# A change to a kernel

A Trainium2 kernel in raw Bass for eight cores. Each change is traced through the code before it is run; then its result is given, and at the end why.

## The reference

~~~python
import math
import jax, jax.numpy as jnp
from jax import lax
import numpy as np
D_MODEL = 1024
BATCH = 8
SEQ = 2048
DEPTH = 4
DEC_BATCH = 128
DEC_SEQ = 8
PAST_LEN = 16384
PAGE_SIZE = 128
N_MIXERS = 2
POOL_WINDOWS = (2, 4, 8, 16)
POOL_GROUPS = len(POOL_WINDOWS)
POOL_GW = D_MODEL // POOL_GROUPS
POOL_MAXW = max(POOL_WINDOWS)
POOL_BUF = POOL_MAXW - 1
GLA_HEADS = 4
GLA_DK = D_MODEL // 2
GLA_DV = D_MODEL
GLA_DKH = GLA_DK // GLA_HEADS
GLA_DVH = GLA_DV // GLA_HEADS
GLA_GATE_RANK = 16
GLA_GATE_TEMP = 16.0
GLA_CHUNK = 32
GLA_IN = 2 * GLA_DK + 2 * GLA_DV + GLA_GATE_RANK
D_FF = ((8 * D_MODEL + 3 * 256 - 1) // (3 * 256)) * 256
N_POOL_LAYERS = (DEPTH + 1) // 2
N_GLA_LAYERS = DEPTH // 2
EPS = 1e-6
kernel_name = "pool_gla_hybrid_decoder_step"
def rmsnorm(x, g):
    xf = x.astype(jnp.float32)
    y = xf * lax.rsqrt(jnp.mean(xf * xf, axis=-1, keepdims=True) + EPS)
    return y.astype(x.dtype) * g
def swiglu(h, w1, w3, w2):
    return (jax.nn.silu(h @ w1) * (h @ w3)) @ w2
def pool_mixer(u, ctx, pos, w_pool, scale):
    B, T, D = u.shape
    ext = jnp.concatenate([jnp.zeros((B, 1, D), u.dtype), ctx.astype(u.dtype), u], axis=1)
    cs = jnp.cumsum(ext.astype(jnp.float32), axis=1)
    lag = jnp.concatenate(
        [cs[:, POOL_MAXW - w:POOL_MAXW - w + T, g * POOL_GW:(g + 1) * POOL_GW]
         for g, w in enumerate(POOL_WINDOWS)], axis=-1)
    sums = (cs[:, POOL_MAXW:] - lag).reshape(B, T, POOL_GROUPS, POOL_GW)
    wins = jnp.array(POOL_WINDOWS, dtype=jnp.int32)
    counts = jnp.minimum(pos[:, None] + 1, wins[None, :]).astype(jnp.float32)
    pooled = sums / counts[None, :, :, None]
    diff = (pooled - u.astype(jnp.float32).reshape(B, T, POOL_GROUPS, POOL_GW)).astype(u.dtype)
    y = jnp.einsum('btgc,gcd->btgd', diff, w_pool).reshape(B, T, D) * scale
    new_ctx = ext[:, -POOL_BUF:]
    return y, new_ctx
def gla_recurrence(q, k, v, log_a, S0):
    B, T, H, _ = q.shape
    C = min(GLA_CHUNK, T)
    n = -(-T // C)
    pad = n * C - T
    def prep(t):
        t = jnp.pad(t.astype(jnp.float32), ((0, 0), (0, pad), (0, 0), (0, 0)))
        return t.reshape(B, n, C, H, t.shape[-1]).transpose(1, 0, 3, 2, 4)
    qs, ks, vs, gs = prep(q), prep(k), prep(v), prep(log_a)
    mask = jnp.tril(jnp.ones((C, C), dtype=bool))[:, :, None]
    def step(S, inp):
        qc, kc, vc, gc = inp
        b = jnp.cumsum(gc, axis=2)
        diff = b[:, :, :, None, :] - b[:, :, None, :, :]
        decay = jnp.exp(jnp.where(mask, diff, -jnp.inf))
        A = jnp.einsum('bhid,bhjd,bhijd->bhij', qc, kc, decay)
        o = jnp.einsum('bhij,bhjv->bhiv', A, vc) + jnp.einsum('bhid,bhdv->bhiv', qc * jnp.exp(b), S)
        b_last = b[:, :, -1:, :]
        S_new = jnp.exp(b_last[:, :, 0, :, None]) * S + jnp.einsum('bhjd,bhjv->bhdv', kc * jnp.exp(b_last - b), vc)
        return S_new, o
    S_fin, os_ = lax.scan(step, S0.astype(jnp.float32), (qs, ks, vs, gs))
    o = os_.transpose(1, 0, 3, 2, 4).reshape(B, n * C, H, -1)[:, :T]
    return o, S_fin
def gla_mixer(u, S0, w_in, w_a2, b_a, norm_w, w_o):
    B, T, _ = u.shape
    proj = u @ w_in
    q = proj[..., :GLA_DK].reshape(B, T, GLA_HEADS, GLA_DKH) * (GLA_DKH ** -0.5)
    k = proj[..., GLA_DK:2 * GLA_DK].reshape(B, T, GLA_HEADS, GLA_DKH)
    v = proj[..., 2 * GLA_DK:2 * GLA_DK + GLA_DV].reshape(B, T, GLA_HEADS, GLA_DVH)
    r = proj[..., 2 * GLA_DK + GLA_DV:2 * GLA_DK + 2 * GLA_DV]
    a_low = proj[..., 2 * GLA_DK + 2 * GLA_DV:]
    log_a = (jax.nn.log_sigmoid((a_low @ w_a2 + b_a).astype(jnp.float32)) / GLA_GATE_TEMP)
    log_a = log_a.reshape(B, T, GLA_HEADS, GLA_DKH)
    o, S = gla_recurrence(q, k, v, log_a, S0)
    o = o * lax.rsqrt(jnp.mean(o * o, axis=-1, keepdims=True) + EPS)
    o = o.astype(u.dtype) * norm_w.reshape(GLA_HEADS, GLA_DVH)
    o = o.reshape(B, T, GLA_DV) * jax.nn.silu(r)
    return o @ w_o, S.astype(S0.dtype)
def trunk(x, pool_ctx, gla_S, pos, norm_mix, norm_ffn, norm_final, pool_w, pool_scale,
          gla_w_in, gla_w_a2, gla_b_a, gla_norm, gla_w_o, ffn_w1, ffn_w3, ffn_w2):
    new_pool, new_gla = [], []
    for i in range(DEPTH):
        h = rmsnorm(x, norm_mix[i])
        j = i // N_MIXERS
        if i % N_MIXERS == 0:
            y, c = pool_mixer(h, pool_ctx[j], pos, pool_w[j], pool_scale[j])
            new_pool.append(c)
        else:
            y, S = gla_mixer(h, gla_S[j], gla_w_in[j], gla_w_a2[j], gla_b_a[j], gla_norm[j], gla_w_o[j])
            new_gla.append(S)
        x = x + y
        x = x + swiglu(rmsnorm(x, norm_ffn[i]), ffn_w1[i], ffn_w3[i], ffn_w2[i])
    return rmsnorm(x, norm_final), jnp.stack(new_pool), jnp.stack(new_gla)
def setup_inputs(seed: int = 0) -> dict:
    key = jax.random.key(seed)
    ks = jax.random.split(key, 20)
    f32 = jnp.float32
    nrm = lambda k, shape, s: jax.random.normal(k, shape, f32) * s
    return {
        "x_prompt": nrm(ks[0], (BATCH, SEQ, D_MODEL), 1.0),
        "x_sample": nrm(ks[1], (DEC_BATCH, DEC_SEQ, D_MODEL), 1.0),
        "state_pool": nrm(ks[2], (N_POOL_LAYERS, DEC_BATCH, POOL_BUF, D_MODEL), 1.0),
        "state_gla": nrm(ks[3], (N_GLA_LAYERS, DEC_BATCH, GLA_HEADS, GLA_DKH, GLA_DVH), 0.3),
        "norm_mix": 1.0 + nrm(ks[4], (DEPTH, D_MODEL), 0.02),
        "norm_ffn": 1.0 + nrm(ks[5], (DEPTH, D_MODEL), 0.02),
        "norm_final": 1.0 + nrm(ks[6], (D_MODEL,), 0.02),
        "pool_w": nrm(ks[7], (N_POOL_LAYERS, POOL_GROUPS, POOL_GW, POOL_GW), POOL_GW ** -0.5),
        "pool_scale": 1.0 + nrm(ks[8], (N_POOL_LAYERS, D_MODEL), 0.1),
        "gla_w_in": nrm(ks[9], (N_GLA_LAYERS, D_MODEL, GLA_IN), D_MODEL ** -0.5),
        "gla_w_a2": nrm(ks[10], (N_GLA_LAYERS, GLA_GATE_RANK, GLA_DK), GLA_GATE_RANK ** -0.5),
        "gla_b_a": nrm(ks[11], (N_GLA_LAYERS, GLA_DK), 0.1),
        "gla_norm": 1.0 + nrm(ks[12], (N_GLA_LAYERS, GLA_DV), 0.02),
        "gla_w_o": nrm(ks[13], (N_GLA_LAYERS, GLA_DV, D_MODEL), GLA_DV ** -0.5),
        "ffn_w1": nrm(ks[14], (DEPTH, D_MODEL, D_FF), D_MODEL ** -0.5),
        "ffn_w3": nrm(ks[15], (DEPTH, D_MODEL, D_FF), D_MODEL ** -0.5),
        "ffn_w2": nrm(ks[16], (DEPTH, D_FF, D_MODEL), D_FF ** -0.5),
    }
def reference(x_prompt, x_sample, state_pool, state_gla, norm_mix, norm_ffn, norm_final, pool_w, pool_scale,
              gla_w_in, gla_w_a2, gla_b_a, gla_norm, gla_w_o, ffn_w1, ffn_w3, ffn_w2):
    B, T = x_prompt.shape[0], x_prompt.shape[1]
    Bs, Ts = x_sample.shape[0], x_sample.shape[1]
    pos_prompt = jnp.arange(T, dtype=jnp.int32)
    pos_sample = PAST_LEN + jnp.arange(Ts, dtype=jnp.int32)
    pool0 = jnp.zeros((N_POOL_LAYERS, B, POOL_BUF, D_MODEL), x_prompt.dtype)
    gla0 = jnp.zeros((N_GLA_LAYERS, B, GLA_HEADS, GLA_DKH, GLA_DVH), jnp.float32)
    y_prompt, new_pool_prompt, new_gla_prompt = trunk(
        x_prompt, pool0, gla0, pos_prompt, norm_mix, norm_ffn, norm_final, pool_w, pool_scale,
        gla_w_in, gla_w_a2, gla_b_a, gla_norm, gla_w_o, ffn_w1, ffn_w3, ffn_w2)
    y_sample, new_pool_sample, new_gla_sample = trunk(
        x_sample, state_pool, state_gla, pos_sample, norm_mix, norm_ffn, norm_final, pool_w, pool_scale,
        gla_w_in, gla_w_a2, gla_b_a, gla_norm, gla_w_o, ffn_w1, ffn_w3, ffn_w2)
    return (y_prompt, y_sample, new_pool_prompt, new_gla_prompt, new_pool_sample, new_gla_sample)
~~~

## The kernel

This version passes the check below. Parts that the changes do not touch are left out, as marked.

~~~python
import contextlib
import collections
import numpy as np
import concourse.bass as bass
import concourse.mybir as mybir
from concourse.bass_utils import run_bass_kernel_spmd
F32 = mybir.dt.float32
BF16 = mybir.dt.bfloat16
AF = mybir.ActivationFunctionType
ALU = mybir.AluOpType
D = 1024
NC8 = 8
NCH = 8
# ... lines 14 to 16 left out
NT = SEQ + NSS * TS
# ... lines 18 to 21 left out
STS = [(0, 512), (512, 512), (1024, 512), (1536, 512), (2048, 128)]
SAMPLE = 4
# ... lines 24 to 27 left out
V_MIX = 0
# ... lines 29 to 33 left out
C_ID = 0
# ... lines 35 to 37 left out
C_IC = 400
NCONST = 460
# ... lines 40 to 42 left out
class Prog:
# ... lines 44 to 51 left out
        self.at = {e: 0.0 for e in self.ENGS}
# ... lines 53 to 57 left out
    def regions(ap):
# ... lines 59 to 77 left out
        if inner_s != 1 or nouter > 64:
            hi = f0 + sum((c - 1) * abs(s) for s, c in free) + 1
# ... lines 80 to 86 left out
        return ap.tensor.name.startswith("ps")
# ... lines 88 to 95 left out
        for lo, hi in ranges:
# ... lines 97 to 113 left out
    def add(self, eng, fn, reads=(), writes=(), is_dma=False, extra=(), took=0.3):
# ... lines 115 to 203 left out
    def finalize(self, nc, stack):
# ... lines 205 to 242 left out
        for ins in allins:
# ... lines 244 to 259 left out
            for k, (sem, val, d) in need_d.items():
# ... lines 261 to 263 left out
                ins.waits.append((sem, val))
# ... lines 265 to 268 left out
            for d in sorted(need_e.values(), key=lambda x: -x.uid):
                if known[d.eng] >= d.semval:
                    continue
                ins.waits.append((self.esem[d.eng], d.semval))
# ... lines 273 to 301 left out
class Step:
    __slots__ = ("fn", "need", "give", "urgent", "lane", "seq", "cells")
    def __init__(self, fn, need=(), give=(), urgent=False, lane=0):
        self.fn = fn
        self.urgent = urgent
        self.need = tuple(need)
        self.give = tuple(give)
        self.lane = lane
        self.seq = None
        self.cells = None
# ... lines 312 to 322 left out
class Ring:
# ... lines 324 to 334 left out
    def pump(self, most=None):
# ... lines 336 to 338 left out
        while most != 0 and self.free and self.todo:
            s = self.free.popleft()
            key, load = self.todo.popleft()
            self.held[key] = (s, load(s))
            most = most - 1 if most is not None else None
    def view(self, key):
        if self.still and key not in self.held:
            load = [f for k, f in self.todo if k == key][0]
# ... lines 347 to 351 left out
    def done(self, key):
        if self.still:
            return
        s, _ = self.held.pop(key)
# ... lines 356 to 360 left out
        for _ in range(k):
# ... lines 362 to 371 left out
def merge(P, banks, rings, counts, main, groups, slack, behind):
# ... lines 373 to 408 left out
    while True:
# ... lines 410 to 423 left out
        if heads:
# ... lines 425 to 429 left out
            if pick is None:
# ... lines 431 to 435 left out
                if cand:
                    t, _, s = min(cand)
# ... lines 438 to 446 left out
def build_program():
# ... lines 448 to 474 left out
    with stack:
        def sb(name, shape, dt):
            return stack.enter_context(nc.sbuf_tensor(name, list(shape), dt))
        xT = sb("xT", [128, NCH, NT], F32)
        hT = sb("hT", [128, NCH, NT], BF16)
# ... lines 480 to 485 left out
        cst = sb("cst", [128, NCONST], F32)
        smk = sb("smk", [128, NSCAN], BF16)
        idb = sb("idb", [128, 128], BF16)
# ... lines 489 to 498 left out
        class Area:
            def __init__(self, at):
                self.at = at
            def take(self, nbytes):
                r = self.at
                self.at += (nbytes + 127) // 128 * 128
                assert self.at <= ARENA_BYTES, self.at
                return r
            def f(self, n):
                o = self.take(4 * n)
                return arena[:, o // 4: o // 4 + n]
            def b(self, n):
                o = self.take(2 * n)
                return arena_b[:, o // 2: o // 2 + n]
# ... lines 513 to 519 left out
        def mm(out, lhsT, rhs, start=True, stop=True):
            k = many(rhs) * (4 if rhs.dtype == F32 else 1)
            return P.add("pe", lambda e: e.matmul(out, lhsT, rhs, start=start, stop=stop),
                         reads=[lhsT, rhs], writes=[out], took=max(k, 128) / 2400.0 + 0.003)
# ... lines 524 to 539 left out
        def tt(eng, out, in0, in1, op):
            return P.add(eng, lambda e: e.tensor_tensor(out, in0, in1, op), reads=[in0, in1], writes=[out],
                         took=dve_us(many(out)))
# ... lines 543 to 546 left out
        def stt(out, in0, scalar, in1, op0, op1):
            reads = [in0, in1] + ([] if isinstance(scalar, (int, float)) else [scalar])
            return P.add("dve", lambda e: e.scalar_tensor_tensor(out, in0, scalar, in1, op0, op1),
                         reads=reads, writes=[out], took=dve_us(many(out)) + 0.03)
        def scan(out, data0, data1, initial, op0, op1):
            reads = [data0, data1] + ([] if isinstance(initial, (int, float)) else [initial])
            return P.add("dve", lambda e: e.tensor_tensor_scan(out, data0, data1, initial, op0, op1),
                         reads=reads, writes=[out], took=dve_us(2 * many(out)))
        def cp(eng, out, in_):
            if eng == "act":
                return act(out, in_, AF.Copy)
            return P.add(eng, lambda e: e.tensor_copy(out, in_), reads=[in_], writes=[out], took=dve_us(many(out)))
        def memset(eng, out, val):
            return P.add(eng, lambda e: e.memset(out, val), writes=[out], took=dve_us(many(out)))
# ... lines 561 to 566 left out
        def vcol(base, idx):
            return vecs[:, base + idx: base + idx + 1]
# ... lines 569 to 572 left out
        ident = cst[:, C_ID:C_ID + 128]
# ... lines 574 to 586 left out
        def plan_ffn(p, l):
# ... lines 588 to 591 left out
            def rows(c0, g, m):
                def load(s):
                    v = s[:, 0:g * 256].rearrange("p (k n) -> p k n", k=g)
                    dma("pool", v, w2[l][c0 * 128:(c0 + g) * 128, m * 128:(m + 2) * 128]
                        .rearrange("(k p) n -> p k n", p=128))
                    return v
                return load
            def wide(c0, i):
                def load(s):
                    v = s.rearrange("p (k n) -> p k n", k=2)
                    dma("pool", v, w2[l][(c0 + 2 * i) * 128:(c0 + 2 * i + 2) * 128, :]
                        .rearrange("(k p) n -> p k n", p=128))
                    return v
# ... lines 605 to 615 left out
        def plan_gla(p, j):
            wi = w_in[j].rearrange("(k p) n -> p k n", p=128)
            def qk(h):
                def load(s):
                    v = s.rearrange("p (a k n) -> p a k n", a=2, k=8)
                    for a in range(2):
                        dma("pool", v[:, a], wi[:, :, a * 512 + h * 128:a * 512 + (h + 1) * 128])
                    return v
                return load
            def vr(h, base):
                def load(s):
                    v = s.rearrange("p (k n) -> p k n", k=8)
                    dma("pool", v, wi[:, :, base + h * 256:base + (h + 1) * 256])
                    return v
                return load
            def wo(h):
                def load(s):
                    v = s.rearrange("p (k n) -> p k n", k=2)
                    dma("pool", v, w_o[j][h * 256:(h + 1) * 256, :].rearrange("(k p) n -> p k n", p=128))
                    return v
                return load
# ... lines 637 to 641 left out
        def plan_pool(j):
            def load(s):
                v = s.rearrange("p (g k n) -> p g k n", g=4, k=2)
                dma("pool", v, pool_w[j].rearrange("g (k p) n -> p g k n", p=128))
                return v
            gring.plan(("pw", j), load)
        rsn = Count()
        counts = [rsn]
        def norm_stat_steps(t, got, need=(), lane=0):
            t0, n = STS[t]
            def sq(c):
                act(hT[:, c:c + 2, t0:t0 + n], xT[:, c:c + 2, t0:t0 + n], AF.Square, scale=1.0 / 32.0)
            def ones(cs):
                for c in cs:
                    mm(got["b"][:, 0:n], onesb[:, :], hT[:, c, t0:t0 + n], start=(c == 0), stop=(c == NCH - 1))
            def s2():
                got["b"] = banks.get()
                ones(range(0, 4))
            def s3():
                ones(range(4, 8))
                rs = rstd[rsn.next() % 2 if lane == 0 else lane % 2]
                act(rs[:, 0:n], got["b"][:, 0:n], AF.Ln, bias=EPS)
                act(rs[:, 0:n], rs[:, 0:n], AF.Exp, scale=-0.5)
                banks.put(got["b"])
                got["rs"] = rs
            return [Step(lambda c=c: sq(c), [("xm",) + k[1:] + (c + 1,) for k in need], lane=lane) for c in (0, 2, 4, 6)] + [
                Step(s2, lane=lane), Step(s3, lane=lane)]
        def weave(body, tail):
            at = len(body) - 4
            out = body[:at + 2]
            for i in range(2):
                out += [tail[i], body[at + 2 + i]]
            return out + tail[2:]
        def norm_steps(t, gbase, need=(), give=(), lane=0):
            t0, n = STS[t]
            got = {"rs": rstd[0]}
            def apply(cs):
                for c in cs:
                    stt(hT[:, c, t0:t0 + n], xT[:, c, t0:t0 + n], vcol(gbase, c), got["rs"][:, 0:n],
                        ALU.mult, ALU.mult)
            return norm_stat_steps(t, got, need, lane) + [
                Step(lambda: apply(range(0, 4)), urgent=True, lane=lane),
                Step(lambda: apply(range(4, 8)), give=give, urgent=True, lane=lane)]
        def ffn_steps(p, l, half, tanh):
            tiles = HALVES[half]
            steps = []
            nth = Count()
            counts.append(nth)
            def ab(bi, c0, pr, jj, t, last):
                t0, n = STS[t]
                j = 2 * pr + jj
                cs = slice(jj * 128, (jj + 1) * 128)
                st = {}
                def s1():
                    W1 = fring.view((p, bi, "w1", pr))
                    a = st["a"] = banks.get()
                    for k in range(NCH):
                        mm(a[:, 0:n], W1[:, k, cs], hT[:, k, t0:t0 + n], start=(k == 0), stop=(k == NCH - 1))
                    th = st["th"] = fth[nth.next() % 2]
                    if tanh:
                        act(th[:, 0:n], a[:, 0:n], AF.Tanh, scale=0.5)
                    else:
                        act(th[:, 0:n], a[:, 0:n], AF.Silu)
                        banks.put(a)
                    if last:
                        fring.done((p, bi, "w1", pr))
                def s2():
                    W3 = fring.view((p, bi, "w3", pr))
                    b = banks.get()
                    th = st["th"]
                    if tanh:
                        stt(th[:, 0:n], th[:, 0:n], 1.0, st["a"][:, 0:n], ALU.add, ALU.mult)
                        banks.put(st["a"])
                    for k in range(NCH):
                        mm(b[:, 0:n], W3[:, k, cs], hT[:, k, t0:t0 + n], start=(k == 0), stop=(k == NCH - 1))
                    tt("dve", gb[:, j, HCOL[t]:HCOL[t] + n], th[:, 0:n], b[:, 0:n], ALU.mult)
                    banks.put(b)
                    if last:
                        fring.done((p, bi, "w3", pr))
                need = [("fn", l, t)] if bi == 0 and j == 0 else []
                return [Step(s1, need), Step(s2)]
            def yy(bi, g, m, t, last, give):
                t0, n = STS[t]
                wide = p == 8 and bi == 3
                def s():
                    py = banks.get()
                    ms = slice((m % 2) * 128, (m % 2 + 1) * 128)
                    for j in range(g):
# ... lines 730 to 733 left out
                        mm(py[:, 0:n], wt, gb[:, j, HCOL[t]:HCOL[t] + n], start=(j == 0), stop=(j == g - 1))
                    x = xT[:, m, t0:t0 + n]
                    if tanh:
                        stt(x, py[:, 0:n], 0.5, x, ALU.mult, ALU.add)
                    else:
                        tt("dve", x, py[:, 0:n], x, ALU.add)
                    banks.put(py)
                    if last and wide:
                        if m == NCH - 1:
# ... lines 743 to 746 left out
                return Step(s, give=give)
            blocks = blocks_of(p)
            for bi, (c0, g) in enumerate(blocks):
                final = bi == len(blocks) - 1
                abs_ = {(pr, t): [x for jj in range(2) for x in ab(bi, c0, pr, jj, t, t == tiles[-1] and jj == 1)]
                        for pr in range(g // 2) for t in tiles}
                ys = {(m, t): yy(bi, g, m, t, t == tiles[-1] and (m % 2 == 1),
                                 ([("xm", l, t, m)] + [("x", l, t)] * (m == NCH - 1)) if final else ())
                      for m in range(NCH) for t in tiles}
                if p == 8 and final:
                    for t in tiles:
                        for pr in range(g // 2):
                            steps += abs_[pr, t]
                        steps += [ys[m, t] for m in range(NCH)]
                    continue
                if p == 1 and bi == 0:
                    for t in (0, 1):
                        for pr in range(g // 2):
                            steps += abs_[pr, t]
                        steps += [ys[m, t] for m in range(NCH)]
                    for pr in range(g // 2):
                        steps += abs_[pr, SAMPLE]
                    steps += [ys[m, SAMPLE] for m in range(NCH)]
                    continue
                if bi == 0:
                    order = [(pr, t) for t in tiles for pr in range(g // 2)]
                else:
                    order = [(pr, t) for pr in range(g // 2) for t in tiles]
                for o_ in order:
                    steps += abs_[o_]
                if final:
                    steps += [ys[m, t] for t in tiles for m in range(NCH)]
                else:
# ... lines 780 to 839 stand in the diff
            def grp(g):
                def s():
                    PW = gring.view(("pw", j))
                    for m in range(2):
                        pb = banks.get()
                        for k in range(2):
                            mm(pb[:, 0:n], PW[:, g, k, m * 128:(m + 1) * 128], hT[:, 2 * g + k, t0:t0 + n],
                               start=(k == 0), stop=(k == 1))
                        c = 2 * g + m
                        stt(xT[:, c, t0:t0 + n], pb[:, 0:n], vcol(V_PSC + j * 8, c), xT[:, c, t0:t0 + n],
                            ALU.mult, ALU.add)
                        banks.put(pb)
                return s
            return [Step(grp(g)) for g in range(4)]
        ebn = Count()
        counts.append(ebn)
        def pool_prompt_steps(l, si, need=()):
            j = l // 2
            t0, n = STS[si]
            got = {}
            def chunk(c):
                def s():
# ... lines 862 to 892 stand in the diff
            si = SAMPLE
            t0, n = STS[si]
            got = {}
            ES = ESF[:, 16:384].rearrange("p (b n) -> p b n", b=16)
            SW3 = SWN[:, :].rearrange("p (b n) -> p b n", b=16)
            def s0():
                for part, (r0, nr) in enumerate([(0, 128), (128, 112)]):
                    dma("sp", STG[part][0:nr, :], sp_in[j].rearrange("b r d -> (b r) d")[r0:r0 + nr, :])
                dma("sp", nps[j][:, 0:7, :], sp_in[j][:, 8:15, :])
                memset("dve", ESF[:, 0:16], 0.0)
            def ctx(c):
                def s():
                    pc = banks.get()
                    for part, (r0, nr) in enumerate([(0, 128), (128, 112)]):
                        mm(pc[:, r0:r0 + nr], STG[part][0:nr, c * 128:(c + 1) * 128], ident[0:nr, 0:nr])
                    cp("act", ES[:, :, 0:15], pc[:, 0:240].rearrange("p (b r) -> p b r", b=16))
                    banks.put(pc)
                return s
            def chunk(c):
# ... lines 912 to 919 stand in the diff
                        return
                    scan(SWN[:, :], ESF[:, 16:384], ESF[:, 16 - w:384 - w], 0.0, ALU.add, ALU.subtract)
                    stt(hT[:, c, t0:t0 + n].rearrange("p (b t) -> p b t", b=16), SW3[:, :, 15:23], 1.0 / w,
                        ES[:, :, 15:23], ALU.mult, ALU.subtract)
                return s
            def turn(c):
                def s():
                    if c % 4 == 0:
                        got["u"] = banks.get()
                    mm(got["u"][:, (c % 4) * 128:(c % 4 + 1) * 128], USc[:, :], ident)
                    if c % 4 == 3:
                        got["u%d" % (c // 4)] = got["u"]
                return s
            def outs():
                for half in range(2):
                    cp("act", STG[0][:, half * 512:(half + 1) * 512], got["u%d" % half][:, :])
                    banks.put(got["u%d" % half])
                for b in range(NSS):
                    dma("sp", nps[j][b, 7:15, :], STG[0][b * 8:(b + 1) * 8, :])
            steps = [Step(s0, urgent=True)] + norm_stat_steps(si, got, need)
            for c in range(NCH):
                steps += [Step(ctx(c)), Step(chunk(c), urgent=True), Step(turn(c))]
            return steps + pool_mm_steps(j, si) + [Step(outs)]
        def pool_out(j):
            def outp():
# ... lines 945 to 951 stand in the diff
                gring.done(("pw", j))
            return Step(outp)
        def pool_steps(l, half):
            steps = []
            for t in HALVES[half]:
                need = [("x", l - 1, t)] if l > 0 else []
                ns = norm_steps(t, V_FFN + l * 8, give=[("fn", l, t)])
                if t == SAMPLE:
                    steps += pool_sample_steps(l, need) + ns
                else:
                    steps += weave(pool_prompt_steps(l, t, need), ns)
            if half == 1:
                steps.append(pool_out(l // 2))
            return steps
        GA = Area(0)
        Ust = GA.f(1024).rearrange("p (h n) -> p h n", h=4)
        ec = GA.f(64).rearrange("p (h t n) -> p h t n", h=4, t=4)
        ecs = GA.f(16)
        e1 = GA.f(512)
        Ep = GA.f(512)
        qtb = [GA.b(512) for _ in range(2)]
        kt = GA.b(512)
        khtok = GA.b(512).rearrange("p (t n) -> p t n", t=4)
        At = GA.b(512).rearrange("p (t n) -> p t n", t=4)
        vt = GA.b(1024).rearrange("p (t n) -> p t n", t=4)
        sr = GA.b(1024).rearrange("p (c n) -> p c n", c=2)
        og = GA.b(1024).rearrange("p (c n) -> p c n", c=2)
        rs2 = GA.f(512)
        tmpf_o = [GA.take(2048) for _ in range(2)]
        tmpf = [arena[:, o // 4:o // 4 + 512] for o in tmpf_o]
        Sbf = GA.b(1280).rearrange("p (t n) -> p t n", t=5)
        S0f = [GA.f(512).rearrange("p (b n) -> p b n", b=2) for _ in range(3)]
        S0b = [GA.b(512).rearrange("p (b n) -> p b n", b=2) for _ in range(4)]
# ... lines 985 to 987 left out
        def gla_steps(p, l, half):
            j = l // 2
            tiles = HALVES[half]
# ... lines 991 to 996 left out
            if half == 0:
                steps.append(Step(gate_w, urgent=True, lane=2))
            def alow(t):
                t0, n = STS[t]
                def s():
                    pb = banks.get()
                    for k in range(NCH):
                        mm(pb[0:16, 0:n], WAL[:, k, :], hT[:, k, t0:t0 + n], start=(k == 0), stop=(k == NCH - 1))
                    cp("act", AL[0:16, HCOL[t]:HCOL[t] + n], pb[0:16, 0:n])
                    banks.put(pb)
                return Step(s, lane=2)
            for t in tiles:
                steps += norm_steps(t, V_MIX + l * 8, need=[("x", l - 1, t)], lane=2) + [alow(t)]
            units = [(h, t) for h in range(4) for t in tiles]
            def unit(i):
                h, t = units[i]
                t0, n = STS[t]
                nt = n // 128
                smp = t == SAMPLE
                tg0 = t0 // 128
                first, lastu = t in (0, 2), t == tiles[-1]
                qt = qtb[i % 2]
                mask = cst[:, C_MASK_S:C_MASK_S + 128] if smp else cst[:, C_MASK_P:C_MASK_P + 128]
# ... lines 1020 to 1026 left out
                def g1a():
                    X = B["X"] = banks.get()
                    mm(X[:, 0:n], WA[0:17, h * 128:(h + 1) * 128], AL[0:17, HCOL[t]:HCOL[t] + n])
# ... lines 1030 to 1033 left out
                def g2():
                    scan(e1[:, 0:n], sm, e1[:, 0:n], 0.0, ALU.mult, ALU.add)
                    act(Ep[:, 0:n], e1[:, 0:n], AF.Exp, scale=-1.0 / 16.0)
                    act(e1[:, 0:n], e1[:, 0:n], AF.Exp, scale=1.0 / 16.0)
                    if smp:
                        cp("dve", ecs[:, :], Ep[:, 7:128:8])
                    else:
                        cp("dve", ec[:, h, t, :], Ep[:, 127:512:128])
                def q():
                    b = banks.get()
                    for k in range(NCH):
                        mm(b[:, 0:n], W("qk")[:, 0, k, :], hT[:, k, t0:t0 + n], start=(k == 0), stop=(k == NCH - 1))
                    stt(qt[:, 0:n], b[:, 0:n], scale_q, Ep[:, 0:n], ALU.mult, ALU.mult)
                    banks.put(b)
                def k_():
                    b = banks.get()
                    for k in range(NCH):
                        mm(b[:, 0:n], W("qk")[:, 1, k, :], hT[:, k, t0:t0 + n], start=(k == 0), stop=(k == NCH - 1))
                    tt("dve", kt[:, 0:n], b[:, 0:n], e1[:, 0:n], ALU.mult)
                    banks.put(b)
                    drop("qk")
                def r(c):
                    def s():
                        b = banks.get()
                        for k in range(NCH):
                            mm(b[:, 0:n], W("r")[:, k, c * 128:(c + 1) * 128], hT[:, k, t0:t0 + n],
                               start=(k == 0), stop=(k == NCH - 1))
                        act(tmpf[c][:, 0:n], b[:, 0:n], AF.Tanh, scale=0.5)
                        stt(sr[:, c, 0:n], tmpf[c][:, 0:n], 1.0, b[:, 0:n], ALU.add, ALU.mult)
# ... lines 1063 to 1066 left out
                def v(half_):
                    def s():
                        ts_ = [x for x in (2 * half_, 2 * half_ + 1) if x < nt]
                        if ts_:
                            b = banks.get()
                            for i_, x in enumerate(ts_):
                                for k in range(NCH):
                                    mm(b[:, i_ * 256:(i_ + 1) * 256], hT[:, k, t0 + x * 128:t0 + (x + 1) * 128],
                                       W("v")[:, k, :], start=(k == 0), stop=(k == NCH - 1))
                            nn = len(ts_)
                            cp("act", vt[:, ts_[0]:ts_[0] + nn, :], b[:, 0:nn * 256].rearrange("p (t n) -> p t n", t=nn))
# ... lines 1078 to 1081 left out
                def a():
                    b = banks.get()
                    for x in range(nt):
                        sl = slice(x * 128, (x + 1) * 128)
                        mm(b[:, sl], kt[:, sl], qt[:, sl])
                    tt("dve", At[:, 0:nt, :], b[:, 0:n].rearrange("p (t n) -> p t n", t=nt),
                       mask.unsqueeze(1).broadcast_to([128, nt, 128]), ALU.mult)
                    banks.put(b)
                def tr():
                    b = banks.get()
                    for x in range(nt):
                        sl = slice(x * 128, (x + 1) * 128)
                        mm(b[:, sl], kt[:, sl], idb[:, :])
                    if smp:
                        cp("act", khs[:, :], b[:, 0:n])
                    else:
                        cp("act", khtok[:, 0:nt, :], b[:, 0:n].rearrange("p (t n) -> p t n", t=nt))
# ... lines 1099 to 1158 left out
                    def f():
                        for e in es:
                            for i_ in range(2):
                                b_ = 2 * e + i_
                                for c in range(2):
                                    mm(B["O"][c][:, b_ * 8:b_ * 8 + 8], S0b[e % 4][:, i_, c * 128:(c + 1) * 128],
                                       qt[:, b_ * 8:b_ * 8 + 8], start=False, stop=(b_ == NSS - 1))
                            if e < 4:
                                s0b_load(e + 4)
                        if es[-1] == 7:
                            osq()
                    return f
                def eighth(e):
                    def f():
                        Sf = S0f[e % 3]
                        q_ = e // 2
                        Db = banks.get()
                        mm(Db[:, :], khs[32 * q_:32 * q_ + 32, :], vm[32 * q_:32 * q_ + 32, (e % 2) * 2:(e % 2) * 2 + 2, :])
                        tt("dve", Sf, Sf, Db[:, :].rearrange("p (b n) -> p b n", b=2), ALU.add)
                        banks.put(Db)
                        for i_ in range(2):
                            b_ = 2 * e + i_
                            act(Sf[:, i_, :], Sf[:, i_, :], AF.Copy, scale=ecs[:, b_:b_ + 1])
                        dma("sp", ngs[j][2 * e:2 * e + 2, h].rearrange("b d v -> d b v"), Sf)
                        if e + 3 < 8:
                            s0f_load(e + 3)
# ... lines 1185 to 1199 left out
                def w(ms):
                    def s():
                        for m in ms:
                            py = banks.get()
                            for c in range(2):
                                mm(py[:, 0:n], W("o")[:, c, m * 128:(m + 1) * 128], og[:, c, 0:n],
                                   start=(c == 0), stop=(c == 1))
                            tt("dve", xT[:, m, t0:t0 + n], py[:, 0:n], xT[:, m, t0:t0 + n], ALU.add)
# ... lines 1208 to 1216 left out
            def st(*fns, urgent=False, lane=0):
# ... lines 1218 to 1221 left out
                if fs:
                    steps.append(Step(run, urgent=urgent, lane=lane))
            PR, BA, SS = 4, 3, 5
            st(U[0]["g1a"], U[0]["g1b"], lane=PR)
            st(U[0]["g2"], urgent=True, lane=PR)
            for i in range(len(U) + 1):
# ... lines 1228 to 1232 left out
                st(Bu.get("s"), urgent=True, lane=PR)
                if A and A["smp"]:
                    st(A["s0"], urgent=True, lane=BA)
# ... lines 1236 to 1248 left out
                st(Bu.get("g"), urgent=True, lane=BA)
# ... lines 1250 to 1258 left out
                if Bu and Bu["h"] == 3:
                    ns = norm_steps(Bu["t"], V_FFN + l * 8, give=[("fn", l, Bu["t"])], lane=BA)
                    steps.append(ns[0])
# ... lines 1262 to 1266 left out
                st(N.get("g2"), urgent=True, lane=PR)
# ... lines 1268 to 1271 left out
        FA = Area(0)
        ystg = [FA.f(1024) for _ in range(6)]
        dg = FA.f(1024).rearrange("p (c n) -> p c n", c=8)
        rst = [FA.f(32) for _ in range(2)]
        def final_steps(half):
            steps = []
            def gains():
                for c in range(NCH):
                    ts1("dve", dg[:, c, :], ident, vcol(V_FIN, c), ALU.mult)
            if half == 0:
                steps.append(Step(gains))
            def tile(t):
                t0, n = STS[t]
                nt = n // 128
                rs = rst[t % 2]
                got = {}
                def sq(c):
                    act(hT[:, c:c + 2, t0:t0 + n], xT[:, c:c + 2, t0:t0 + n], AF.Square, scale=1.0 / 32.0)
                def stat():
                    b = banks.get()
                    for x in range(nt):
                        for c in range(NCH):
                            mm(b[:, x * 8:x * 8 + 8], hT[:, c, t0 + x * 128:t0 + (x + 1) * 128], onesb[:, 0:8],
                               start=(c == 0), stop=(c == NCH - 1))
                    act(rs[:, 0:nt * 8], b[:, 0:nt * 8], AF.Ln, bias=EPS)
                    act(rs[:, 0:nt * 8], rs[:, 0:nt * 8], AF.Exp, scale=-0.5)
                    banks.put(b)
                def turn(i):
                    x, hf = i // 2, i % 2
                    def s():
                        pb = got[i] = banks.get()
                        for cc in range(4):
                            c = hf * 4 + cc
                            mm(pb[:, cc * 128:(cc + 1) * 128], xT[:, c, t0 + x * 128:t0 + (x + 1) * 128], dg[:, c, :])
                    return s
                def out(i):
                    x, hf = i // 2, i % 2
                    tg = t0 // 128 + x
                    def s():
                        st = ystg[tg % 6]
                        o_ = st[:, hf * 512:(hf + 1) * 512]
                        if hf == 0:
                            act(o_, got[i][:, :], AF.Copy, scale=rs[:, x * 8:x * 8 + 1])
                        else:
                            ts1("dve", o_, got[i][:, :], rs[:, x * 8:x * 8 + 1], ALU.mult)
                            dma("sp", y_out[tg * 128:(tg + 1) * 128, :], st)
                        banks.put(got[i])
                    return s
                early = 6 if t == 3 else 0
                for c in (0, 2, 4, 6):
                    steps.append(Step(lambda c=c: sq(c), [("xm", 3, t, c + 1)]))
                steps.extend(Step(turn(i)) for i in range(early))
                steps.append(Step(stat))
                for i in range(2 * nt):
                    if i >= early:
                        steps.append(Step(turn(i)))
                    steps.append(Step(out(i)))
                    if i == early - 1:
                        steps.extend(Step(turn(k)) for k in range(early, 2 * nt))
                        early = 2 * nt
            for t in HALVES[half]:
                tile(t)
            return steps
        plan_pool(0)
        plan_gla(2, 0)
        plan_gla(3, 0)
        plan_pool(1)
        plan_gla(6, 1)
        plan_gla(7, 1)
        for p in range(1, 9):
            plan_ffn(p, (p - 1) // 2)
        gring.pump(1)
        gring.lend(fring, 4)
        def pump_all():
            if not fring.still:
                fring.pump()
                gring.pump()
        main = [[] for _ in range(10)]
        side = [[] for _ in range(10)]
        for p in range(1, 9):
            main[p] = ffn_steps(p, (p - 1) // 2, (p - 1) % 2, p in (2, 3, 6, 7))
        for p in range(0, 8):
            l, half = p // 2, p % 2
# ... lines 1355 to 1361 stand in the diff
                for c in range(NCH):
                    side[p] += p0[6 + c:7 + c] + more[c * per:(c + 1) * per]
                side[p] += [Step(pump_all, urgent=True)] + p0[14:] + p1[6:]
                side[p] += input_steps(SAMPLE) + p2[:1] + p2[1:]
                continue
            side[p] += pool_steps(l, half) if l % 2 == 0 else gla_steps(p, l, half)
        side[8] = final_steps(0)
        side[9] = final_steps(1)
        flat = [x for m in main for x in m]
        groups = [side[0] + side[1], side[2] + side[3], side[4] + side[5], side[6] + side[7], side[8] + side[9]]
        merge(P, banks, [fring, gring], counts, flat, groups, 0.15, BEHIND)
        P.finalize(nc, stack)
        with nc.Block() as block:
            @block.tensor
            def _(e):
                P.emit("pe", e)
            @block.scalar
            def _(e):
                P.emit("act", e)
            @block.vector
            def _(e):
                P.emit("dve", e)
            @block.gpsimd
            def _(e):
                P.emit("pool", e)
            @block.sync
            def _(e):
                P.emit("sp", e, final=True)
    return nc, P
def _make_consts():
# ... lines 1392 to 1400 left out
    for g in range(4):
        w = 2 << g
        t = np.arange(15)
        c[:, C_IC + g * 15:C_IC + (g + 1) * 15] = (1.0 / np.minimum(t + 1, w)).astype(np.float32)[None, :]
# ... lines 1405 to 1410 left out
def _colvec(v):
    v = np.asarray(v, np.float32).reshape(-1, NCH, 128)
    return np.ascontiguousarray(v.transpose(2, 0, 1).reshape(128, -1))
_CACHE = {}
def kernel(x_prompt, x_sample, state_pool, state_gla, norm_mix, norm_ffn, norm_final, pool_w, pool_scale,
# ... lines 1416 to 1420 left out
    nc, _ = _CACHE["nc"]
# ... lines 1422 to 1430 left out
    for c in range(NC8):
# ... lines 1432 to 1436 left out
        in_maps.append(m)
# ... lines 1438 to 1447 left out
~~~

## The check

Each version is built for the chip and then run in the instruction-level simulator with its race detector on. The run must end, and the outputs must be finite and agree with the reference within bounds. A version can fail by a data race, a semaphore race, a deadlock, NaN or inf, wrong values, a read of memory that it has not written, or a refusal by the build. The simulator fills memory that was never written with NaN and refuses most reads of bytes that still belong to an earlier tile. The race detector takes semaphore waits and drains, with what follows from them, as order. Queue order serves between TensorE's matmuls and transposes, except in the row-tile case below; on another engine it does not order a compute instruction's write after an earlier compute instruction's read, whatever the distance. It also counts as data races, when nothing orders them, two engines on one PSUM bank and 32-partition quadrant, reads included; two matmuls from different row tiles of one tiling mode into one bank and quadrant; and two Pool instructions in which different Q7 cores both read or both write the same 16 partitions, the cores being counted from each operand's start partition. A wait on an engine's compute instruction covers its earlier compute instructions. Most reads of SBUF or PSUM bytes last written under another tensor's name are refused, padding included.

## Change 1, to the kernel above

~~~diff
--- before.py
+++ after.py
@@ -780,60 +780,38 @@
                     steps += [ys[m, t] for m in range(NCH) for t in tiles]
             return steps
         PA = Area(0)
-        EB = [PA.f(528) for _ in range(4)]
-        WB = [PA.f(512) for _ in range(2)]
-        HAL = PA.f(128).rearrange("p (c n) -> p c n", c=8)
-        WL = PA.f(8)
+        EC = PA.f(8 * 544).rearrange("p (c n) -> p c n", c=8)
+        WB = [PA.f(528) for _ in range(2)]
         T15 = PA.f(15)
         STG = [PA.f(1024) for _ in range(2)]
         ESF = PA.f(384)
         SWN = PA.f(368)
         USc = PA.f(128)
-        IA = Area(PA.at)
-        iobuf = STG
-        ihi = [IA.b(1024) for _ in range(2)]
-        ilo = [IA.b(1024) for _ in range(2)]
         IF = Area(PA.at)
-        iobuf4 = STG + [IF.f(1024) for _ in range(2)]
+        iobuf = STG + [IF.f(1024)]
         def input_steps(si):
             t0, n = STS[si]
             steps = []
-            plain = True
             def one(t):
-                io, hi, lo = iobuf[t % 2], ihi[t % 2], ilo[t % 2]
-                if plain:
-                    io = iobuf4[t % 4]
-                def s1():
+                io = iobuf[t % 3]
+                def load():
                     dma("sp", io, xin[t * 128:(t + 1) * 128, :])
-                def conv():
-                    cp("act", hi[:, :], io[:, :])
-                    tt("dve", lo[:, :], io[:, :], hi[:, :], ALU.subtract)
-                def s2():
+                def turn():
                     for half in range(2):
                         pb = banks.get()
                         for cc in range(4):
                             c = half * 4 + cc
-                            if plain:
-                                mm(pb[:, cc * 128:(cc + 1) * 128], io[:, c * 128:(c + 1) * 128], ident)
-                                continue
-                            mm(pb[:, cc * 128:(cc + 1) * 128], hi[:, c * 128:(c + 1) * 128], idb[:, :],
-                               start=True, stop=False)
-                            mm(pb[:, cc * 128:(cc + 1) * 128], lo[:, c * 128:(c + 1) * 128], idb[:, :],
-                               start=False, stop=True)
-                        cp("act" if half == 0 or plain else "dve", xT[:, half * 4:half * 4 + 4, t * 128:(t + 1) * 128],
+                            mm(pb[:, cc * 128:(cc + 1) * 128], io[:, c * 128:(c + 1) * 128], ident)
+                        cp("act", xT[:, half * 4:half * 4 + 4, t * 128:(t + 1) * 128],
                            pb[:, :].rearrange("p (c n) -> p c n", c=4))
                         banks.put(pb)
-                return s1, s2, conv
+                return Step(load, urgent=True), Step(turn)
             pairs = [one(t) for t in range(t0 // 128, (t0 + n) // 128)]
-            ahead = 3 if plain else 2
-            for pr in pairs[:ahead]:
-                steps.append(Step(pr[0], urgent=True))
-            for i, (_, s2, conv) in enumerate(pairs):
-                if not plain:
-                    steps.append(Step(conv))
-                if i + ahead < len(pairs):
-                    steps.append(Step(pairs[i + ahead][0], urgent=True))
-                steps.append(Step(s2))
+            steps += [p[0] for p in pairs[:2]]
+            for i, (_, turn) in enumerate(pairs):
+                if i + 2 < len(pairs):
+                    steps.append(pairs[i + 2][0])
+                steps.append(turn)
             return steps
         def pool_mm_steps(j, t):
             t0, n = STS[t]
@@ -862,31 +840,28 @@
                     w = 2 << (c // 2)
                     rs = got["rs"]
                     en = ebn.next()
-                    Eb = EB[en % 4]
+                    Eb = EC[:, c, :]
                     Wb = WB[en % 2]
-                    if si == 0:
-                        memset("pool", Eb[:, 0:16], 0.0)
-                    else:
-                        cp("pool", Eb[:, 0:16], HAL[:, c, :])
-                    stt(Eb[:, 16:16 + n], xT[:, c, t0:t0 + n], vcol(V_MIX + l * 8, c), rs[:, 0:n],
+                    lo = 33 - w
+                    stt(Eb[:, 32:32 + n], xT[:, c, t0:t0 + n], vcol(V_MIX + l * 8, c), rs[:, 0:n],
                         ALU.mult, ALU.mult)
-                    cp("pool", HAL[:, c, :], Eb[:, n:n + 16])
                     if w == 2:
                         if si == 0:
-                            cp("dve", Eb[:, 15:16], Eb[:, 16:17])
-                        tt("dve", hT[:, c, t0:t0 + n], Eb[:, 15:15 + n], Eb[:, 16:16 + n], ALU.subtract)
-                        return
-                    scan(Wb[:, 0:n], Eb[:, 16:16 + n], Eb[:, 16 - w:16 - w + n],
-                         0.0 if si == 0 else WL[:, c:c + 1], ALU.add, ALU.subtract)
+                            cp("dve", Eb[:, 31:32], Eb[:, 32:33])
+                        tt("dve", hT[:, c, t0:t0 + n], Eb[:, 31:31 + n], Eb[:, 32:32 + n], ALU.subtract)
+                    else:
+                        scan(Wb[:, 0:n + w - 1], Eb[:, lo:32 + n], Eb[:, lo - w:32 + n - w], 0.0, ALU.add, ALU.subtract)
+                        stt(hT[:, c, t0:t0 + n], Wb[:, w - 1:w - 1 + n], 1.0 / w, Eb[:, 32:32 + n], ALU.mult, ALU.subtract)
+                    if si == 0 and w > 2:
+                        g = c // 2
+                        tt("dve", T15[:, :], Wb[:, w - 1:w + 14], cst[:, C_IC + g * 15:C_IC + (g + 1) * 15], ALU.mult)
+                        tt("dve", hT[:, c, 0:15], T15[:, :], Eb[:, 32:47], ALU.subtract)
                     if si < 3:
-                        cp("pool", WL[:, c:c + 1], Wb[:, n - 1:n])
-                    stt(hT[:, c, t0:t0 + n], Wb[:, 0:n], 1.0 / w, Eb[:, 16:16 + n], ALU.mult, ALU.subtract)
-                    if si == 0:
-                        g = c // 2
-                        tt("dve", T15[:, :], Wb[:, 0:15], cst[:, C_IC + g * 15:C_IC + (g + 1) * 15], ALU.mult)
-                        tt("dve", hT[:, c, 0:15], T15[:, :], Eb[:, 16:31], ALU.subtract)
+                        cp("pool", Eb[:, 32 - w:32], Eb[:, n + 32 - w:n + 32])
                 return s
-            return (norm_stat_steps(si, got, need) + [Step(chunk(c), urgent=True) for c in range(NCH)]
+            def clean():
+                memset("dve", EC[:, :, 0:32], 0.0)
+            return ([Step(clean)] * (si == 0) + norm_stat_steps(si, got, need) + [Step(chunk(c), urgent=True) for c in range(NCH)]
                     + pool_mm_steps(j, si))
         def pool_sample_steps(l, need=()):
             j = l // 2
@@ -912,8 +887,9 @@
                 def s():
                     w = 2 << (c // 2)
                     rs = got["rs"]
-                    stt(USc[:, :], xT[:, c, t0:t0 + n], vcol(V_MIX + l * 8, c), rs[:, 0:n], ALU.mult, ALU.mult)
-                    cp("pool", ES[:, :, 15:23], USc[:, :].rearrange("p (b t) -> p b t", b=16))
+                    stt(ES[:, :, 15:23], xT[:, c, t0:t0 + n].rearrange("p (b t) -> p b t", b=16), vcol(V_MIX + l * 8, c),
+                        rs[:, 0:n].rearrange("p (b t) -> p b t", b=16), ALU.mult, ALU.mult)
+                    cp("act", USc[:, :].rearrange("p (b t) -> p b t", b=16), ES[:, :, 15:23])
                     if w == 2:
                         tt("dve", hT[:, c, t0:t0 + n].rearrange("p (b t) -> p b t", b=16), ES[:, :, 14:22],
                            ES[:, :, 15:23], ALU.subtract)
@@ -945,7 +921,7 @@
                 for half in range(2):
                     pb = banks.get()
                     for cc in range(4):
-                        mm(pb[0:15, cc * 128:(cc + 1) * 128], HAL[:, half * 4 + cc, 1:16], ident)
+                        mm(pb[0:15, cc * 128:(cc + 1) * 128], EC[:, half * 4 + cc, 529:544], ident)
                     cp("act", STG[1][0:15, half * 512:(half + 1) * 512], pb[0:15, :])
                     banks.put(pb)
                 dma("sp", npp[j], STG[1][0:15, :])
@@ -1355,7 +1331,8 @@
             if p == 0:
                 ps = pool_steps(0, 0)
                 each = 6 + NCH + 4 + 8
-                p0, p1, p2 = ps[:each], ps[each:2 * each], ps[2 * each:]
+                p0, p1, p2 = ps[1:each + 1], ps[each + 1:2 * each + 1], ps[2 * each + 1:]
+                side[p].append(ps[0])
                 side[p] += input_steps(0) + p0[:6] + input_steps(1) + p1[:6]
                 more = [s for si in (2, 3) for s in input_steps(si)]
                 per = (len(more) + 7) // 8
~~~

### Trace

1. The diff, hunk by hunk.
 - Buffers: `EB`, `HAL`, `WL`, `ihi` and `ilo` go. `EC` arrives (8 chunks of 544 f32), `WB` grows to 528, and `iobuf` becomes `STG` plus one tile.
 - `input_steps`: three rotating tiles with two loads ahead; the bf16 split path goes.
 - `pool_prompt_steps`: each chunk keeps a 32-column halo in `EC[:, c, :]`. The scan is longer and starts at 0.0. Pool copies the tail into the halo. A `clean` step zeroes the halos.
 - `pool_sample_steps`: DVE writes `ES` directly, and ACT copies it to `USc`.
 - `pool_out`: reads `EC[..., 529:544]`.
 - Step slicing for `p == 0`: shifted by one for `clean`.

2. Does the arena still hold PA? `ARENA_BYTES` is not printed, but the same arena holds GA. PA in bytes: EC 17408, WB 2 x 2176 = 4352, T15 128, STG 8192, ESF 1536, SWN 1536, USc 512, which makes 33664. IF adds 4096, giving 37760. GA through `S0b`: 4480 for Ust, ec and ecs; 4096 for e1 and Ep; 2048 for qtb; 3072 for kt, khtok and At; 6144 for vt, sr and og; 2048 for rs2; 4096 for tmpf; 2560 for Sbf; 6144 for S0f; 4096 for S0b. That is 38784, which the unchanged lines take under the assert. PA is smaller, so it fits.

3. Does the input rotation overwrite a tile still being read? Tiles 0 and 1 load first. At i=0 tile 2 loads into slot 2, then turn 0 reads slot 0. At i=1 tile 3 loads into slot 0, after turn 0 was added. In the middle, at i=2 of the second group, tile 6's load was emitted after turn 4 and goes to slot 0, while turn 6 follows later. Across groups, tile 4 takes slot 1, whose earlier tile 1 has already turned. Each load is declared through `dma` and each matmul through `reads`, so the WAR edge comes from `P.add`. The last tile, 16, uses slot 1. The sample step reuses STG later through the same tracker. This closes.

4. Is the p=0 slicing right? With `si == 0` the prompt list is 1 + 6 + 8 + 4 = 19 steps. `weave` counts from `len(body) - 4`, so it still splits before the four matmul groups. The woven length is 27 for tile 0 and 26 for tile 1. `ps[0]` is `clean`, appended first; `p0 = ps[1:27]`, `p1 = ps[27:53]`, and p2 is the rest. `p0[6 + c:7 + c]` selects the eight chunk steps and `p0[14:]` the remainder. This agrees.

5. Who writes the halo before the first read? `memset("dve", EC[:, :, 0:32], 0.0)` precedes tile 0 in layer 0, and again in layer 2, because `pool_steps(2, 0)` contains it. For w=16 the lowest scan column is 33-32 = 1, inside the cleared range. Columns 32 to 543 are written by the `stt`. Nothing unwritten is read.

6. Are operands legal and ordered? The scan's length is n+w-1: `lo` to 32+n for data0 and lo-w to 32+n-w for data1, both n+w-1. For w=16 this is 527, within 528. The Pool copy works SBUF to SBUF on the same 128 partitions, with columns 32-w..31 and 544-w..543 disjoint. The Trainium skill says Pool cannot touch PSUM; no PSUM operand occurs here. DVE-to-Pool order comes from the declared reads and writes. Nothing here breaks.

7. Does the longer scan give the window sum? The scan computes state = state + data0[k] - data1[k], with data0[k] = E[33-w+k] and data1[k] = E[33-2w+k], starting from 0. Telescoping gives s_k = (sum of E[33-w+k-w+1 .. 33-w+k]) minus (sum of E[33-2w .. 32-w]). The output uses `Wb[:, w - 1:w - 1 + n]`, so the second sum must be zero.
 For si=0 it is zero, since columns 0..31 are cleared. With w=4, k=3: added E[29..32], subtracted E[25..28], all zeros. Correct.

8. Is that second sum also zero for si=1? The carry at the end of tile 0 is `cp("pool", Eb[:, 32 - w:32], Eb[:, n + 32 - w:n + 32])`. With w=4 and n=512 it writes columns 28, 29, 30, 31 from 540..543, that is u at tokens 508..511. Columns 25, 26 and 27 stay zero, but column 28 now holds u[508].
 The scan starts with data0 at column 29 and data1 at column 25. At k=0, 1, 2 it adds u[509], u[510], u[511] and subtracts zeros. At k=3 it adds E[32] = u[512] and subtracts E[28] = u[508].
 The wanted sum for token 512 is u[509]+u[510]+u[511]+u[512]. The result has an extra -u[508], which was never added.

9. Does the error vanish further on? At k=4 the scan adds u[513] and subtracts E[29] = u[509], which had been added. The offset -u[508] therefore remains through the last k. All 512 tokens of tile 1 in chunk c are shifted by -u[508]/4 after the 1/w scale.
 For w=8, column 24 holds u[504] and the scan begins at 25, giving -u[504]/8. For w=16, column 16 holds u[496] and the scan begins at 17, giving -u[496]/16. Tiles 2 and 3 repeat the fault with their own carried columns. For w=2 no scan runs and only column 31 is read, so group 0 is right.

10. Is the size noticeable? u is RMS-normalised, of size about 1. The offset is about 0.25 in group 1, against a diff of about 0.87, and 0.125 and 0.06 in groups 2 and 3. It feeds `pool_w` and is added to xT for tokens 512 to 2047, in layers 0 and 2, and the GLA states inherit it. Values remain finite. The bounds are not printed, but a shift of this order on three quarters of the prompt tokens is far above bf16 rounding.

11. Remaining places. `pool_out` reads 529..543, exactly tokens 2033..2047 after tile 3, since the copy is skipped at `si < 3`. In the sample path `ES[:, :, 15:23]` is written before ACT reads it into `USc` and before the scan reads `ESF`; `turn` reads `USc` afterwards. Both are right.

12. Weighing: space, slicing, initialisation and ordering close. The halo carries one column too many for a scan seeded with 0.0, and this happens on every schedule. The forecast is finite but wrong prompt outputs.

Verdict before the run: it gives wrong values (chance of passing: 4 in 100).

### Result

The version gave wrong values.

~~~text
output 0 (8, 2048, 1024): relative error 1.706e-01 (under 2e-2 is asked for); farthest at (5, 932, 414): -2.4453141689300537 for -1.1578947305679321
output 1 (128, 8, 1024): relative error 6.337e-03 (under 2e-2 is asked for); farthest at (124, 1, 551): -0.10285692662000656 for -0.054701849818229675
output 2 (2, 8, 15, 1024): relative error 1.037e-01 (under 2e-2 is asked for); farthest at (1, 2, 2, 371): -0.6430529356002808 for 0.10358764231204987
output 3 (2, 8, 4, 128, 256): relative error 1.971e-01 (under 2e-2 is asked for); farthest at (1, 6, 3, 50, 173): -14.422616958618164 for -9.17952823638916
output 4 (2, 128, 15, 1024): relative error 2.311e-03 (under 2e-2 is asked for); farthest at (1, 4, 7, 327): 1.7834923267364502 for 1.744812250137329
output 5 (2, 128, 4, 128, 256): relative error 6.755e-03 (under 2e-2 is asked for); farthest at (1, 4, 3, 62, 230): 5.00791072845459 for 5.15990686416626
~~~

## Trying a fix

Steps 8 and 9 found this fault. It accounts for relative errors 1.706e-01, 1.037e-01 and 1.971e-01 in prompt outputs 0, 2 and 3, while sample outputs 1, 4 and 5 stay below 2e-2. The halo copy must carry only w-1 columns, leaving column 32-w zero.

~~~diff
--- before.py
+++ after.py
@@ -858,5 +858,5 @@
                         tt("dve", hT[:, c, 0:15], T15[:, :], Eb[:, 32:47], ALU.subtract)
                     if si < 3:
-                        cp("pool", Eb[:, 32 - w:32], Eb[:, n + 32 - w:n + 32])
+                        cp("pool", Eb[:, 33 - w:32], Eb[:, n + 33 - w:n + 32])
                 return s
             def clean():
~~~

Column 32-w now keeps the zero from clean, so every column subtracted before the first used sum is zero, and each later one was added w steps earlier. For w=2 the copy still fills column 31. Both slices hold w-1 columns, with no new buffer or engine. The declared accesses shrink with the copy, so ordering should hold; a second value fault hidden by this one is the small remaining risk. Chance of passing: 95 in 100.

The patched version passed the check.

The patched version passed, so the run confirms the narrower halo copy; it was not run on a chip. The patch cures the fault and gives up nothing of the change, nor does the code show another place to mend. One word of the tries is false: "must carry only w-1 columns". By the arithmetic, seeding the scan from column 32-w would serve too.

## Why change 1 failed

The scan telescopes to the window sum minus the sum of E[33-2w .. 32-w], so with seed 0.0 those columns must be zero. The rule comes from the code. The earlier kernel was protected by seeding the scan from `WL[:, c:c + 1]`, the previous tile's last sum.

A chip would be harmed too (not run): the arithmetic is the kernel's own.

The trace in hindsight. The forecast was right, by the real cause. Steps 7 to 9 decided it, and the patched version's pass bears them out.

Step 3 is false in "tile 6's load was emitted after turn 4": in the second group the load of tile 6 is emitted at i=0, before turn 4; its slot 0 was last read by turn 3, so nothing breaks. Step 4 is false in "it still splits before the four matmul groups": `out = body[:at + 2]` keeps the first two matmul groups ahead of the woven steps, though the lengths and slices it gives are right. Step 11 is false in "the copy is skipped at `si < 3`": the copy is made there and skipped at `si == 3`, and it writes only columns 32-w..31, so the columns that `pool_out` reads are right either way.

The result settles step 10's doubt about size: output 0 is off by 1.706e-01 against 2e-2. Outputs 1, 4 and 5 stay within bounds, which fits step 11's reading of the sample path. Steps 3 and 6 rest on the left-out body of `P.add` for ordering.

To carry over. When a carried scan seed is replaced by a halo and a restart from zero, telescope the recurrence and check that every column subtracted was added earlier or is zero. Do it for the second tile, where the halo is no longer all zeros.
